# A change to a kernel

A Trainium2 kernel in raw Bass. Each change is traced through the code before it is run; then its result is given, and at the end why.

## The inputs

From the reference program:

~~~python
D_MODEL = 1024
BATCH = 1
SEQ = 512
DEPTH = 2
PLE_DIM = 256
HEAD_DIM = 64
SB_WIDTH = D_MODEL // 4
SB_HEADS = SB_WIDTH // HEAD_DIM
MLA_WIDTH = D_MODEL // 2
MLA_HEADS = MLA_WIDTH // HEAD_DIM
MLA_NOPE_DIM = 64
MLA_ROPE_DIM = 32
MLA_V_DIM = HEAD_DIM
MLA_Q_RANK = 384
MLA_KV_RANK = 256
CONV_WIDTH = D_MODEL // 4
CONV_K = 3
MIX_WIDTH = SB_WIDTH + MLA_WIDTH + CONV_WIDTH
IN_SIZES = (SB_WIDTH, SB_WIDTH, SB_WIDTH,
            MLA_Q_RANK, MLA_KV_RANK, MLA_ROPE_DIM,
            CONV_WIDTH, CONV_WIDTH, CONV_WIDTH)
IN_WIDTH = sum(IN_SIZES)
D_FF = 2816
Q_BLOCK = 128
ROPE_BASE = 10000.0
EPS = 1e-6
NEG_INF = -1e30
N_HEADS_A = 12
N_KV_A = 4
IDX_HEADS = 8
IDX_DIM = 64
IDX_ROPE_DIM = 32
TOPK_MAX = 256
DIL_PATTERNS = ((128, 1), (512, 4), (2048, 16))
HEADS_PER_DIL = 4
N_MEM_HEADS = 4
MEM_TOKENS = 256
D_FF_2 = ((8 * D_MODEL // 3 + 255) // 256) * 256
BLK = 128
ROPE_THETA = 10000.0
NEG = -1e30
A_IN = sum(A_SIZES)
B_IN = sum(B_SIZES)
def setup_inputs(seed=0):
    out = dict(first_inputs(seed))
    for name, value in second_inputs(seed + 1).items():
        if name != "x":
            out[name + "_2"] = value
    return out
def setup_inputs(seed=0):
    import zlib
    import numpy as np
    out = dict(_drawn_inputs(seed))
    spreads = {}
    factors = {'g_mla_q': 6.565,
     'g_mla_kv': 4.512,
     'g_ple_pre': 3.488,
     'l0_norm_mix_2': 7.922,
     'l0_norm_mem_2': 8.0,
     'l0_norm_ffn_2': 7.766,
     'l1_norm_mix_2': 8.0,
     'l1_norm_mem_2': 22.373,
     'l1_norm_ffn_2': 21.551}
    for name, (base, spread) in spreads.items():
        noise = np.random.default_rng([zlib.crc32(name.encode()), seed]).standard_normal(out[name].shape)
        drawn = base * np.exp(spread * noise) if base else spread * noise
        out[name] = __import__('jax').numpy.asarray(drawn.astype(out[name].dtype))
    for name, factor in factors.items():
        out[name] = (out[name] * factor).astype(out[name].dtype)
    return out
~~~

## The kernel

This version passes the check below. Parts that the changes do not touch are left out, as marked.

~~~python
from contextlib import ExitStack, contextmanager
from dataclasses import dataclass
import numpy as np
import concourse.bass as bass
from concourse import mybir
P = 128
D, S, DEPTH = 1024, 512, 2
KD = D // P
QB = S // P
PLE = 256
HD = 64
FF = 2816
KF = FF // P
# ... lines 14 to 26 left out
TILES = 8
# ... lines 28 to 31 left out
HALF = S // 2
HALF_K = KD // 2
EARLY_M = 4
EARLY_PIECES = 12
UP_PIECES, DOWN_PIECES = 2 * PLAIN, EARLY_PIECES + 3 * (KD - EARLY_M)
FFN_PIECES = UP_PIECES + DOWN_PIECES
FFNS = 2 * DEPTH + 2
RING = 4
# ... lines 40 to 46 left out
W_FFN0, W_MIX1, W_FFN1, W_FINAL, W_MEM0, W_MEM1, W_FIRST = range(0, 56, 8)
W_INV = 56
NW = W_INV + 3
C_ID, C_TRI, C_ONEN, C_PMLA, C_PFULL, C_PIDX = range(0, 6 * P, P)
# ... lines 51 to 57 left out
LOG_EXP = "natural_log_exp_and_others"
# ... lines 59 to 76 left out
    def full(self, s, k=1):
        self.items[s.name] = self.items.get(s.name, 0) + k
        return self._value(s) + self.credit.get(s.name, 0)
# ... lines 80 to 98 left out
def program(nc, A, trips):
# ... lines 100 to 106 left out
    def sb(name, shape, dt=F32, offset=None):
        n = int(np.prod(shape[1:])) * (2 if dt == BF16 else 4)
        o = region(-(-n // 32) * 32) if offset is None else offset
        return nc.alloc_sbuf_tensor_at(name, list(shape), dt, offset=o)
    KB, LINE = 1024, 128
    X = sb("X", [P, KD, S])
    HHo, HLo = region(16 * KB), region(16 * KB)
    HH = sb("HH", [P, KD, S], F32R, offset=HHo)
    HL = sb("HL", [P, KD, S], F32R, offset=HLo)
    slot_at = [region(8 * KB) for _ in range(RING)]
    RS = sb("RS", [P, S])
    RYo = region(2 * KB)
    RY = sb("RY", [P, S], offset=RYo)
    YSS = sb("YSS", [P, S])
# ... lines 121 to 128 left out
    Y = sb("Y", [P, KD, S], offset=Yo)
# ... lines 130 to 133 left out
    VALL = sb("VALL", [P, DEPTH * NV + NW])
# ... lines 135 to 146 left out
    raw = [sb(f"raw{j}", [P, TILES * P], offset=o) for j, o in enumerate(slot_at)]
    WL = [sb(f"WL{j}", [P, TILES * P], F32R, offset=o) for j, o in enumerate(slot_at)]
    WH = [sb(f"WH{j}", [P, TILES * P], F32R, offset=o + 4 * KB) for j, o in enumerate(slot_at)]
    HID = sb("HID", [P, KF, S], offset=ar)
    HIDL = sb("HIDL", [P, KF, S], F32R, offset=ar)
# ... lines 152 to 170 left out
    VT = sb("VT", [P, 3, QB, 4 * HD], offset=ar + 76 * KB)
# ... lines 172 to 177 left out
    XM = sb("XM", [P, 2, QB, 2 * 4 * QB], offset=ar + 44 * KB + 1856)
# ... lines 179 to 181 left out
    OL = {"dil": sb("OLb", [P, KD // 2, S], F32R, offset=ar + 64 * KB), "mla": HL}
    OL["dsa"] = sb("OLa", [P, KD, S], F32R, offset=ar + 24 * KB)
    OH["mem_dil"], OL["mem_dil"] = OH["dil"], OL["dil"]
    PH = sb("PH", [P, 2, S], F32R, offset=HHo + 12 * KB)
    PL = sb("PL", [P, 2, S], F32R, offset=HLo + 12 * KB)
    PRAW = sb("PRAW", [P, 2, S], offset=HLo + 8 * KB)
# ... lines 188 to 193 stand in the diff
    SBE = [sb("SBE0", [P, 2, S], offset=SQo), sb("SBE1", [P, 2, S], offset=ar + 52 * KB)]
    SBL = sb("SBL", [P, 2, 10 * P], offset=Yo)
    SBW = sb("SBW", [P, 2, 10 * P], offset=HHo + 4 * KB)
    POSI = sb("POSI", [P, S], I32, offset=HLo)
    POSF = sb("POSF", [P, S], offset=HLo + 2 * KB)
    ARG = sb("ARG", [P, 2, S], offset=HLo + 4 * KB)
    newF = sb("newF", [P, 2, S], offset=HHo)
# ... lines 201 to 207 stand in the diff
        return ctx.enter_context(nc.semaphore(name))
    landed = [sem(f"w_landed{j}") for j in range(RING + 4)]
    a_in, c_in, b_in, a2_in, d_in, ac_in = map(sem, ("a_in", "c_in", "b_in", "a2_in", "d_in", "ac_in"))
    sum_ready, part_hi, part_lo, part_used = map(sem, ("sum_ready", "part_hi", "part_lo", "part_used"))
    seeded, left_read, quad_scaled, quad_silu, quad_done = map(sem, ("seeded", "left_read", "quad_scaled", "quad_silu", "quad_done"))
# ... lines 213 to 219 stand in the diff
    vec_in, cf_in, consts_in = sem("vec_in"), sem("cf_in"), sem("consts_in")
    consts_ok = sem("consts_ok")
    dve_step = sem("dve_step")
    act_step = sem("act_step")
    x_ready, x_held = sem("x_ready"), sem("x_held")
    hh_ready, hl_ready = sem("hh_ready"), sem("hl_ready")
    sq_ready, sq_used = sem("sq_ready"), sem("sq_used", 2)
    xs_ready, xsum_ready = sem("xs_ready"), sem("xsum_ready")
    xms_ready = sem("xms_ready")
    rs_ready, ry_ready = sem("rs_ready"), sem("ry_ready")
    ysq_ready, yss_step, out_free = sem("ysq_ready"), sem("yss_step"), sem("out_free", 2)
    ms_ready = sem("ms_ready")
    half_out, half_sq, half_ms, half_ry = map(sem, ("half_out", "half_sq", "half_ms", "half_ry"))
# ... lines 233 to 239 stand in the diff
    sbo_ready = sem("sbo_ready")
    cv_ready = sem("cv_ready")
# ... lines 242 to 247 left out
    s_ready, nm_ready, p_exp, p_norm, pt_ready, pv_done = map(sem, ("s_ready", "nm_ready", "p_exp", "p_norm", "pt_ready", "pv_done"))
    pt_done = sem("pt_done", 2)
    part_done = sem("part_done")
    lg_ready, lr_ready, lr_used = sem("lg_ready"), sem("lr_ready"), sem("lr_used", 4)
# ... lines 252 to 258 stand in the diff
    pos_in, tab_saved = sem("pos_in"), sem("tab_saved")
    tab_arg, tab_ok = sem("tab_arg"), sem("tab_ok")
    out_done = sem("out_done")
    saved = {k: nc.dram_tensor(f"table_{k}", (P, 2, S), F32, kind="Internal").ap() for k in "FI"}
    ident, tri, onen = cf[:, C_ID:C_ID + P], cf[:, C_TRI:C_TRI + P], cf[:, C_ONEN:C_ONEN + P]
    W_AT = DEPTH * NV
    w_col = lambda c: VALL[:, W_AT + c:W_AT + c + 1]
# ... lines 266 to 336 left out
    def heads_out(t, bank, which, group):
        end, size, c, b = out_groups(which)[group]
        if b is None:
            return t[which][:, c], bank
        return t[which][:, c:c + 3, b * P:(b + 1) * P], bank[:, 0:3 * P].rearrange("p (c n) -> p c n", c=3)
    def ended_group(which, pairs_done):
        ends = [g[0] for g in out_groups(which)]
# ... lines 344 to 350 stand in the diff
        return (PA, PB)[(pair + (which == "mla")) % 2]
    def score_bank(which, i):
# ... lines 353 to 393 left out
    PART_SLOTS = (8, 0, 1, 9, 2, 10, 3)
# ... lines 395 to 426 left out
    def _(sp):
        n = Counts(sp, credit, trips)
        turn = 0
        def load(j, lag, into=landed):
            v = n.room(piece_used)
            sp.wait_ge(piece_used, v + (AHEAD - lag))
            sp.dma_start(raw[j][:], A["w"][bass.ds(v - 1, 1)].rearrange("a p n -> p (a n)")).then_inc(into[j], 16)
        def ring(pieces, lag=RING):
            nonlocal turn
            for _ in range(pieces):
                load(turn % RING, lag)
                turn += 1
        def rounds(pieces):
            with n.loop(pieces // RING):
                ring(RING)
        def border():
            ring(RING)
            load(RING, RING + 1)
            load(RING + 1, RING + 2)
# ... lines 446 to 456 stand in the diff
                load(SPARE, 3)
                used = (2, 3, 5)
            else:
                ring(RING + 2)
# ... lines 461 to 463 left out
            plain = n.now(piece_used) - UP_PIECES
            a, c, b, a2 = (raw[slots[i]][:] for i in (0, 1, 3, 4))
            v = n.room(pair_index)
            sp.wait_ge(piece_used, plain + used[0])
            part(a, v, 0, a_in)
            sp.wait_ge(piece_used, plain + used[1])
            part(c, v, 1, c_in)
            sp.wait_ge(piece_used, plain + used[2])
# ... lines 472 to 474 left out
            with n.loop(PAIRS - 1):
                v = n.room(pair_index)
                sp.wait_ge(part_used, n.full(part_used))
                part(a, v, 0, a_in)
                sp.wait_ge(part_lo, n.full(part_lo, 4))
                n.full(part_lo, PRODUCTS - 4)
                part(DX, v, 2, d_in)
                sp.wait_ge(part_used, n.full(part_used))
                part(c, v, 1, c_in)
                sp.wait_ge(part_used, n.full(part_used, 2))
                part(b, v, 3, b_in)
                sp.wait_ge(part_used, n.full(part_used))
# ... lines 487 to 489 left out
            turn = 0
            for j, products in enumerate((2, 1, 2, 2)):
                sp.wait_ge(part_used, n.full(part_used, products))
                sp.nop(nofuse=True)
                load(j, RING, down_in)
# ... lines 495 to 502 stand in the diff
            rounds(KD)
            ffn()
# ... lines 505 to 508 left out
        ffn(False)
        rounds(IN_DIL + 4 + KD // 2)
        ffn(False)
        for k in range(KD):
            sp.wait_ge(yb_ready, DEPTH * KD + k + 1)
            sp.dma_start(A["out"][k], Y[:, k]).then_inc(out_done, 16)
        sp.wait_ge(out_done, 16 * KD)
    @block.gpsimd
    def _(pool):
        n = Counts(pool, credit, trips)
        pool.memset(zero[:], 0.0).then_inc(w_hi, 1)
        pool.wait_ge(w_hi, n.full(w_hi))
        turn = 0
        def split(j, tiles):
            w = tiles * P
            pool.wait_ge(landed[j], n.full(landed[j], 16))
            pool.tensor_tensor(WH[j][:, 0:w], raw[j][:, 0:w], zero[:, 0:1].broadcast_to([P, w]), ALU.subtract).then_inc(w_hi, 1)
            pool.wait_ge(w_hi, n.full(w_hi))
            pool.tensor_tensor(WL[j][:, 0:w], raw[j][:, 0:w], WH[j][:, 0:w], ALU.subtract).then_inc(w_split, 1)
        def ring(pieces, tiles=TILES):
            nonlocal turn
            for _ in range(pieces):
                split(turn % RING, tiles)
                turn += 1
# ... lines 533 to 535 left out
        def border():
            ring(RING)
            pool.wait_ge(hl_ready, n.full(hl_ready, 6))
# ... lines 539 to 541 left out
        def add_to(slot, v, j, s):
            pool.dma_start(raw[slot][:], A["ws"][bass.ds((v - 1) * 4 + j, 1)].rearrange("a p n -> p (a n)"), accum_op=ALU.add).then_inc(s, 16)
        def sums(slots, first):
# ... lines 545 to 547 left out
            pool.tensor_tensor(raw[slots[1]][:], raw[slots[1]][:], DX, ALU.add).then_inc(sum_ready, 1)
            pool.wait_ge(sum_ready, n.full(sum_ready))
            if not first:
                pool.wait_ge(part_used, n.full(part_used, 3))
            pool.wait_ge(a_in, n.full(a_in, 16))
            pool.tensor_tensor(raw[slots[2]][:], raw[slots[1]][:], raw[slots[0]][:], ALU.add).then_inc(sum_ready, 1)
            pool.wait_ge(sum_ready, n.full(sum_ready))
            if not first:
                pool.wait_ge(part_used, n.full(part_used, 3))
                n.full(part_used)
            pool.wait_ge(b_in, n.full(b_in, 16))
            pool.tensor_tensor(raw[slots[5]][:], raw[slots[2]][:], raw[slots[3]][:], ALU.add).then_inc(sum_ready, 1)
            n.full(sum_ready)
# ... lines 561 to 571 stand in the diff
                split(SPARE + 1, TILES)
                split(RING - 1, TILES)
                split(SPARE, TILES)
                pool.wait_ge(piece_used, n.full(piece_used, 4))
                n.full(piece_used, FFN_PIECES - 4)
            else:
                n.full(hl_ready, KD)
                ring(RING + 2)
                split(SPARE, TILES)
                split(SPARE + 1, TILES)
                pool.wait_ge(piece_used, n.full(piece_used, 6))
                n.full(piece_used, FFN_PIECES - 6)
            sums(slots, True)
            with n.loop(PAIRS - 1):
# ... lines 586 to 593 stand in the diff
            rounds(KD)
            n.full(piece_used, IN_A + MH + KD)
            ffn()
            n.full(piece_used, 2 + KD)
            ring(RING)
            split(RING, TILES)
            split(RING + 1, TILES)
            n.full(hl_ready, KD)
            ring(RING)
        border()
        rounds(12)
        pool.wait_ge(ch_ready, n.now(ch_ready) + DEPTH * (KQ + KKV) + KD)
        for half in (slice(0, 4), slice(4, 8)):
            pool.tensor_tensor(NL[:, half], NRAW[:, half], NH[:, half], ALU.subtract).then_inc(cl_ready, 4)
# ... lines 608 to 620 left out
    def _(pe):
# ... lines 622 to 624 left out
        def next_slot():
            nonlocal taken
            taken += 1
            return (taken - 1) % RING
        def piece(slot, out, hi, lo, tiles, start=True, stop=True, cols=(0, P), first_tile=0, done=piece_used):
            for t in range(tiles):
# ... lines 631 to 633 left out
                mm = pe.matmul(out, WH[slot][:, w], lo[:, t], start=False, stop=stop and t == tiles - 1)
            if done is not None:
                mm.then_inc(done, 1)
        def chunk_high(slot, out, k, skip=False):
            w = slice(k * P, (k + 1) * P)
            pe.matmul(out, WH[slot][:, w], HH[:, k], start=k == 0, stop=False, skip_group_check=skip)
            pe.matmul(out, WL[slot][:, w], HH[:, k], start=False, stop=False, skip_group_check=skip)
        def chunk_low(slot, out, k, skip=False):
            mm = pe.matmul(out, WH[slot][:, k * P:(k + 1) * P], HL[:, k], start=False, stop=k == KD - 1, skip_group_check=skip)
            if k == KD - 1:
                mm.then_inc(piece_used, 1)
# ... lines 645 to 648 left out
        def first_four(outs, fill=0):
# ... lines 650 to 672 left out
        def first_four_by_halves(outs):
# ... lines 674 to 703 left out
            pe.wait_ge(hl_ready, n.full(hl_ready))
            for s, o in two + third:
                chunk_low(s, o, 1, True)
            for k in range(2, KD):
                pe.wait_ge(hh_ready, n.full(hh_ready))
# ... lines 709 to 712 left out
                pe.wait_ge(hl_ready, n.full(hl_ready))
# ... lines 714 to 717 left out
        def first_two_by_chunk(outs):
            two = [(next_slot(), out) for out in outs]
            pe.wait_ge(w_split, n.full(w_split, 2))
            for k in range(KD):
                pe.wait_ge(hh_ready, n.full(hh_ready))
                for slot, out in two:
                    chunk_high(slot, out, k)
                pe.wait_ge(hl_ready, n.full(hl_ready))
                for slot, out in two:
                    chunk_low(slot, out, k)
        def whole(out, slot=None):
            slot = next_slot() if slot is None else slot
            pe.wait_ge(w_split, n.full(w_split))
            piece(slot, out, HH, HL, KD)
        def whole_around_mean_square(out, slot):
            pe.wait_ge(w_split, n.full(w_split))
# ... lines 734 to 753 stand in the diff
                pe.wait_ge(part_lo, n.full(part_lo, 2 if i == 3 else 1))
            slot = slots[i]
            for half in range(2):
                o = out[:, tokens_of(half)]
                for k in range(HALF_K):
                    w = slice((half * HALF_K + k) * P, (half * HALF_K + k + 1) * P)
                    pe.matmul(o, WH[slot][:, w], hi[:, k], start=start and half == 0 and k == 0, stop=False, skip_group_check=True)
                    pe.matmul(o, WL[slot][:, w], hi[:, k], start=False, stop=False, skip_group_check=True)
                    mm = pe.matmul(o, WH[slot][:, w], lo[:, k], start=False, stop=half == 1 and k == HALF_K - 1, skip_group_check=True)
            mm.then_inc(part_used, 1)
        def pair(p, slots, first=False):
            def sums_split():
                if first:
# ... lines 767 to 784 left out
        def ffn(normed=True, first=False, after_heads=False, by_halves=False):
            nonlocal taken
            slots = PART_SLOTS
            assert taken % RING == 0
            if normed:
                outs = (gate_bank(0), up_bank(0), gate_bank(1), up_bank(1))
                if first:
                    first_by_piece(outs)
                elif after_heads:
                    first_four_by_halves(outs)
                else:
                    first_four(outs, BORDER_FILL)
# ... lines 797 to 801 left out
                if first:
                    keep_clock(MS_Y, S)
                elif after_heads:
# ... lines 805 to 811 stand in the diff
                    whole(up_bank(m))
                pe.wait_ge(gu_free, n.room(gu_free))
# ... lines 814 to 817 left out
            pair(0, slots, first=True)
            pe.wait_ge(gu_free, n.room(gu_free))
            pair(1, slots)
            with n.loop((PAIRS - 3) // 2):
                for p in range(2):
                    pe.wait_ge(quad_done, n.full(quad_done, 4))
                    pair(p, slots)
# ... lines 825 to 829 left out
            for ks in EARLY_K:
                pe.wait_ge(down_lo, n.full(down_lo))
                slot = next_slot()
                for j, k in enumerate(ks):
                    pe.wait_ge(hid_ready, hid + k + 1)
                    for m in range(EARLY_M):
# ... lines 836 to 838 left out
                        mm = pe.matmul(down_bank(m), WH[slot][:, w], HIDL[:, k], start=False, stop=k == KF - 1)
                mm.then_inc(piece_used, 1)
            pe.wait_ge(quad_done, n.full(quad_done, 4))
            for m in range(KD):
# ... lines 843 to 847 left out
                for q, tiles in enumerate(DOWN):
                    pe.wait_ge(down_lo, n.full(down_lo))
                    if by_halves and m == KD - 1:
                        slot, hi, lo = next_slot(), HIDH[:, 8 * q:], HIDL[:, 8 * q:]
                        mm = half_piece(slot, 0, hi, lo, range(tiles), q == 0, q == 2)
                        if q == 2:
                            mm.then_inc(half_out, 1)
                        mm = half_piece(slot, 1, hi, lo, range(tiles), q == 0, q == 2, q == 2)
# ... lines 856 to 860 left out
        def half_piece(slot, half, hi, lo, order, start=True, stop=True, mean_square=False, late={}):
            out, tokens = LAST[half], tokens_of(half)
            for i, t in enumerate(order):
# ... lines 864 to 870 left out
                mm = pe.matmul(out, WH[slot][:, w], lo[:, t, tokens], start=False, stop=stop and i == len(order) - 1)
# ... lines 872 to 972 left out
        def stick_breaking_and_latent_heads():
# ... lines 974 to 986 left out
            def r(i):
                c, b, x = SB_UNITS[i]
                pe.wait_ge(zsp_ready, n.full(zsp_ready))
                for k in range(b, QB):
                    o = sb_bank(i)[:, (k - b) * P:]
                    at = slice(sb_at(k), sb_at(k) + sb_w(k))
                    mm = pe.matmul(o, tri if k == b else onen, SBL[:, x, at], start=False, stop=k == QB - 1, skip_group_check=True)
                mm.then_inc(e_ready, 1)
            def pv(c):
                pe.wait_ge(w_ready, w_base + 2 * QB * (c + 1))
                pe.wait_ge(vt_done, n.now(vt_done))
                for b in range(QB):
                    for x in range(2):
                        h = 2 * c + x
                        mm = pe.matmul(PD[64 * x:64 * x + 64, c, b * P:S], VT[:, 0, b, h * HD:(h + 1) * HD],
# ... lines 1002 to 1052 left out
        def turn(which):
# ... lines 1054 to 1056 left out
        def rotate(ropes, first=0):
# ... lines 1058 to 1060 left out
        def dil_scores():
# ... lines 1062 to 1065 left out
            for j, (c, b) in enumerate(DIL_PAIRS):
# ... lines 1067 to 1077 left out
                for x in range(2):
                    pe.matmul(dil_bank(j, x)[:, dil_first(b):2 * P], identb[:], mb[:, M_BAND + dil_first(b):M_CAUSAL + P],
                              start=False, stop=True, skip_group_check=True)
                    mm = pe.matmul(dil_bank(j, x)[:, 2 * P:S], identb[:], mb[:, M_CAUSAL:M_DIL16 + P],
# ... lines 1082 to 1085 left out
        def dil_exchange():
            pe.wait_ge(xm_ready, n.full(xm_ready))
            for layout, at in ((0, E_TO_STEP), (1, E_TO_BLOCK)):
                mm = pe.matmul(MS_X[:, layout * P:(layout + 1) * P], exch[:, at:at + P], XM[:, layout].rearrange("p r n -> p (r n)"),
                               start=layout == 0, stop=layout == 1, skip_group_check=True)
            mm.then_inc(x_got, 1)
        def dil_weigh():
            base, out_base = n.now(pt_done), n.now(ol_ready)
            turns, weighed = 0, 0
            for j in range(len(DIL_PAIRS) + 2):
# ... lines 1096 to 1104 left out
                if j >= 2:
# ... lines 1106 to 1111 left out
                    for i in sorted(range(len(blocks)), key=lambda i: (blocks[i][1], blocks[i][0])):
# ... lines 1113 to 1115 left out
                        mm = pe.matmul(PD[64 * x:64 * x + 64, c, cols], v, PRT["dil"][:, at:at + P], start=b == 0 and k == 1,
# ... lines 1117 to 1120 left out
        def attend(which, last_sums=None):
# ... lines 1122 to 1127 left out
            def scores(j):
# ... lines 1129 to 1139 left out
                for s in range(last + 1):
                    for x, (h, q, segs, values, cols) in enumerate(pairs[j]):
                        qa, key, mask, at_mask, at_key, w = (q, *segs[s]) if q is not None else segs[s]
                        mm = pe.matmul(score_bank(which, 2 * j + x)[:, at_key:at_key + w], qa, key, start=s == 0,
                                       stop=s == last and mask is None, skip_group_check=True)
                for x, (h, q, segs, values, cols) in enumerate(pairs[j]):
                    for seg in segs:
                        mask, at_mask = seg[-4], seg[-3]
                        if mask is not None:
                            mm = pe.matmul(score_bank(which, 2 * j + x)[:, at_mask:at_mask + mask.shape[-1]], identb[:], mask,
# ... lines 1150 to 1163 left out
            def weigh(j):
# ... lines 1165 to 1174 left out
                for b in range(blocks):
                    for x, (h, q, segs, values, cols) in enumerate(pairs[j]):
                        o = PD[64 * x:64 * x + 64, group % 2, cols]
                        mm = pe.matmul(o, values[b], turned(which, j, x * blocks + b), start=b == 0, stop=b == blocks - 1,
# ... lines 1179 to 1197 left out
        def heads_piece(which, slot, out, first_tile=0, done=piece_used):
            order, late = OUT_ORDER[which]
            for i, t in enumerate(order):
# ... lines 1201 to 1205 left out
                mm = pe.matmul(out, WH[slot][:, w], OL[which][:, t], start=False, stop=t == order[-1])
            mm.then_inc(done, 1)
        def out_projection(which, normed=True):
# ... lines 1209 to 1239 left out
        def project_dsa():
# ... lines 1241 to 1288 left out
                if p - INDEX < 8:
                    rotate_chunk(p - INDEX)
# ... lines 1291 to 1297 stand in the diff
            ropes = rope_list("dil")
            for p in range(4, IN_DIL):
# ... lines 1300 to 1305 left out
        def memory_heads():
            pe.wait_ge(ch_ready, n.full(ch_ready, KD))
            pe.wait_ge(cl_ready, n.full(cl_ready, KD))
            for c in range(4):
                pe.wait_ge(pj_done, n.room(pj_done))
                pe.wait_ge(w_split, n.full(w_split))
                piece(next_slot(), PA[:, c % 2, 0:MEM], NH, NL, KD)
        for layer in range(DEPTH):
# ... lines 1314 to 1326 left out
        for kind in ("dsa", "dil"):
# ... lines 1328 to 1341 left out
            else:
                pe.wait_ge(pt_done, n.now(pt_done))
                for m in range(KD):
                    output_room(False)
                    if m % 2 == 0:
                        pe.wait_ge(w_split, n.full(w_split))
# ... lines 1348 to 1354 stand in the diff
        def load(dst, src, s):
            act.dma_start(dst, src).then_inc(s, 16)
# ... lines 1357 to 1363 stand in the diff
        def tables_for(what):
            act.nop(nofuse=True)
            if what == LOG_EXP:
                act.preload_act_table_set(what)
            else:
                act.preload_act_table(what)
        def rstd(src, out, size, ready, extra=0.0, w=S):
            act.activation(out[:, 0:w], src[:, 0:w], ACT.Ln, scale=-1.0 / size, bias=epsc[:, 0:1]).then_inc(act_step, 1)
            act.wait_ge(act_step, n.full(act_step))
            act.activation(out[:, 0:w], out[:, 0:w], ACT.Exp, scale=-0.5, bias=0.0 if not extra else lnsc[:, 0:1]).then_inc(ready, 1)
        def embed(m):
            done = piece_used if m % 4 == 3 else part_done
            act.wait_ge(done, n.full(done))
            act.activation(PROJ[:, m], em_bank(m), ACT.Copy).then_inc(em_done, 1)
        def full(k, gain):
            act.activation(BF[:, k], X[:, k], ACT.Copy, scale=gain(k)).then_inc(bf_ready, 1)
        def pre_norm(gain, embedding=False, plain=False, before_ffn=False, down_high=None):
            for k in range(KD):
                if down_high is not None and k in DOWN_AHEAD:
                    down_high(DOWN_AHEAD[k])
                act.wait_ge(x_ready, n.full(x_ready))
                if gain is not None:
# ... lines 1386 to 1398 stand in the diff
            for k in range(KD):
                if k % 2 == 0:
                    act.wait_ge(x_in[k // 2], 16)
                if k >= 4:
                    act.wait_ge(hl_ready, k - 3)
                act.activation(x_bank(k), X[:, k], ACT.Copy).then_inc(x_held, 1)
                act.activation(HH[:, k], X[:, k], ACT.Copy, scale=gain(k)).then_inc(hh_ready, 1)
            for k in range(KD):
                act.activation(Y[:, k], X[:, k], ACT.Square).then_inc(xs_ready, 1)
            for k in range(KD):
                full(k, gain)
            act.wait_ge(xms_ready, n.full(xms_ready))
            rstd(MS_X, RS, D, rs_ready)
        def residual_by_halves(gain, pieces, before_ffn=False):
            first, second = tokens_of(0), tokens_of(1)
            def high_half(k, tokens, s):
                act.activation(HH[:, k, tokens], X[:, k, tokens], ACT.Copy, scale=gain(k)).then_inc(s, 1)
            def square(k):
                act.activation(Y[:, k], X[:, k], ACT.Square).then_inc(xs_ready, 1)
# ... lines 1418 to 1421 left out
            act.activation(SQ[:, 1, second], LAST[1], ACT.Square).then_inc(ysq_ready, 1)
# ... lines 1423 to 1444 left out
        def residual(gain, embedding=False, before_ffn=False):
# ... lines 1446 to 1458 left out
        def ffn(normed=True, layer=None):
            tables_for(ACT.Silu)
            slots = PART_SLOTS
# ... lines 1462 to 1671 left out
        def attend(which):
# ... lines 1673 to 1685 left out
            def copy_turned(j):
                nonlocal turns
                slots = turned_slots(which)
                if j >= slots:
                    act.wait_ge(pv_done, used_base + j - slots + 1)
                if which == "mla" and j == 1:
                    act.wait_ge(ol_ready, low_base + 4)
                for g, m in groups(pair_blocks(pairs[j])):
                    at = j % slots * 2 * S + g * P
                    act.wait_ge(pt_ready, n.full(pt_ready))
                    act.activation(PRT[which][:, at:at + m * P], PC[:, turns % 2, 0:m * P], ACT.Copy).then_inc(pt_done, 1)
                    turns += 1
            for j in range(len(pairs) + late + weighed_late):
# ... lines 1699 to 1707 left out
                group = ended_group(which, finished)
                if group is not None:
                    act.wait_ge(pv_done, used_base + finished)
# ... lines 1711 to 1716 stand in the diff
        for at_layer[0] in range(DEPTH):
            ffn()
            residual_by_halves(lambda k: v_col(V_PRE_MIX + k), 3)
            n.full(piece_used, IN_A)
            act.wait_ge(pj_done, n.full(pj_done, 6))
            squares([PROJ[:, C_CQ + c] for c in range(KQ)], MS_Y, QR, RY, extra=1.0)
            squares([PROJ[:, C_CQ + KQ + c] for c in range(KKV)], MS_X, KVR, YSS)
            for c in range(KQ + KKV):
                act.activation(CH[:, c], PROJ[:, C_CQ + c], ACT.Copy, scale=v_col(V_MQ + c)).then_inc(ch_ready, 1)
# ... lines 1726 to 1736 left out
            for m in range(KD + 1):
# ... lines 1738 to 1741 left out
                if m > 0:
                    act.wait_ge(yb_ready, n.full(yb_ready))
# ... lines 1744 to 1750 left out
        for kind in ("dsa", "dil"):
# ... lines 1752 to 1759 left out
            def memory_high(k):
                gain = w_col((W_MEM0 if kind == "dsa" else W_MEM1) + k)
# ... lines 1762 to 1793 left out
    def _(dve):
# ... lines 1795 to 1827 left out
        def residual_by_halves(post, gain, scratch):
# ... lines 1829 to 1860 left out
            for k in range(2, KD):
# ... lines 1862 to 1869 left out
                dve.tensor_tensor(X[:, k], X[:, k], scratch, ALU.add).then_inc(x_ready, 1)
# ... lines 1871 to 1873 left out
            low_part(KD - 1, gain)
            add_pair_of_squares(6, 2)
            dve.wait_ge(dve_step, n.now(dve_step))
            dve.tensor_tensor(Y[:, 0], Y[:, 0], Y[:, 1], ALU.add).then_inc(xsum_ready, 1)
        def add_pair_of_squares(at, more):
            dve.wait_ge(xs_ready, n.full(xs_ready, more))
            dve.wait_ge(dve_step, n.now(dve_step))
            dve.tensor_tensor(Y[:, 0:2], Y[:, 0:2], Y[:, at:at + 2], ALU.add).then_inc(dve_step, 1)
            n.full(dve_step)
        def sum_squares():
            dve.wait_ge(xs_ready, n.full(xs_ready, KD))
            step(dve.tensor_tensor(Y[:, 0:4], Y[:, 0:4], Y[:, 4:8], ALU.add))
            step(dve.tensor_tensor(Y[:, 0:2], Y[:, 0:2], Y[:, 2:4], ALU.add))
# ... lines 1887 to 1899 stand in the diff
                    ins.then_inc(xsum_ready, 1)
            def low_and_square(k):
                if gain is not None:
                    low_part(k, gain)
                sum_square(k)
            for m in range(KD):
                if down_low is not None and m in DOWN_AHEAD:
                    down_low(DOWN_AHEAD[m])
                if early_bank is not None and m < EARLY_M:
# ... lines 1909 to 1915 left out
                dve.tensor_tensor(X[:, m], X[:, m], bank, ALU.add).then_inc(x_ready, 1)
# ... lines 1917 to 1920 left out
        def add_squares(m):
            dve.wait_ge(ysq_ready, n.full(ysq_ready, 2 if m == 1 else 1))
            dve.tensor_tensor(YSS[:], SQ[:, 0] if m == 1 else YSS[:], SQ[:, m % 2], ALU.add).then_inc(yss_step, 1)
            dve.wait_ge(yss_step, n.full(yss_step))
        def ffn(normed=True, embedding=False):
            dve.wait_ge(rs_ready, n.full(rs_ready))
            slots = PART_SLOTS
# ... lines 1928 to 1958 left out
            def scale(bank, half, sign):
                by = RS[:, tokens_of(half)].unsqueeze(1).broadcast_to([P, 2, HALF])
# ... lines 1961 to 2151 left out
        def turn(ropes, bank=None, first=0):
# ... lines 2153 to 2318 left out
        def selection_steps(count):
            nonlocal selected
            for _ in range(min(count, len(SELECTION) - selected)):
                selection_step(*SELECTION[selected])
                selected += 1
        def angle(inv, tab, t):
            x, y = ARG[:, 0], ARG[:, 1]
            quarter, shift = ((0.25, np.pi / 2), (0.0, 0.0))[t]
            step(dve.tensor_scalar(x, POSF[:], w_col(W_INV + inv), None, ALU.mult))
            step(dve.tensor_scalar(y, x, 1.0 / TWO_PI, quarter, ALU.mult, ALU.add))
            step(dve.tensor_scalar(y, y, ROUND, None, ALU.add))
            step(dve.tensor_scalar(y, y, ROUND, None, ALU.subtract))
            for part in (PI_A, PI_B, PI_C):
                step(dve.scalar_tensor_tensor(out=x, in0=y, scalar=-part, in1=x, op0=ALU.mult, op1=ALU.add))
# ... lines 2333 to 2339 stand in the diff
            dve.wait_ge(hh_ready, n.full(hh_ready))
            dve.scalar_tensor_tensor(out=HL[:, k], in0=x_bank(k), scalar=w_col(W_FIRST + k), in1=HH[:, k],
                                     op0=ALU.mult, op1=ALU.subtract).then_inc(hl_ready, 1)
            n.full(hl_ready)
# ... lines 2344 to 2351 left out
        for layer in range(DEPTH):
# ... lines 2353 to 2389 left out
        for kind in ("dsa", "dil"):
# ... lines 2391 to 2430 left out
            else:
# ... lines 2432 to 2441 left out
                for p in range(8, IN_DIL):
                    take(kind, p)
                    g, c = p // 6, p % 6
                    if g < 3 and c >= 4:
                        turn(ropes[4 * g + 2 * (c - 4):4 * g + 2 * (c - 4) + 2])
# ... lines 2447 to 2453 left out
                dil_rest()
            plain_residual((1, 1) if kind == "dsa" else (0, 1), lambda k: w_col((W_FFN0 if kind == "dsa" else W_FFN1) + k))
# ... lines 2456 to 2464 stand in the diff
    cf[k, C_ID + k] = 1
    cf[:, C_TRI:C_TRI + P] = -(k[:, None] >= k[None, :]).astype(np.float32)
    cf[:, C_ONEN:C_ONEN + P] = -1
    inv = np.zeros((P, 3), np.float32)
    for col, (c, starts, half) in enumerate(((C_PMLA, (0, 32, 64, 96), ROPE // 2), (C_PFULL, (0, 64), HD // 2), (C_PIDX, (0, 64), 16))):
# ... lines 2470 to 2489 left out
def weight_stream(a):
# ... lines 2491 to 2500 left out
    def ffn(gate, up, down):
        nonlocal ffns
        for m in range(PLAIN):
            put(tiles(gate, m))
            put(tiles(up, m))
        for p in range(PAIRS):
            m = PLAIN + p
            for j, (block, k) in enumerate(((m, 0), (m + PAIRS, 0), (m + PAIRS, HALF_K), (m, HALF_K))):
                for half, w in enumerate((gate, up)):
                    pairs[ffns, p, j, :, half * HALF_K:(half + 1) * HALF_K] = tiles(w, block)[:, k:k + HALF_K]
        ffns += 1
        early = [tiles(down, m) for m in range(EARLY_M)]
        for ks in [(0,)] + [(k, k + 1) for k in range(1, KF - 1, 2)] + [(KF - 1,)]:
            put(*[t[:, k:k + 1] for k in ks for t in early])
        for m in range(EARLY_M, KD):
            t = tiles(down, m)
            for q in range(3):
                put(t[:, 8 * q:8 * q + DOWN[q]])
# ... lines 2519 to 2596 left out
def build(nc, arrays, trips):
    A = {k: nc.dram_tensor(f"in_{k}", v.shape, mybir.dt.from_np(v.dtype), kind="ExternalInput").ap() for k, v in arrays.items()}
    A["out"] = nc.dram_tensor("out_0", (KD, P, S), F32, kind="ExternalOutput").ap()
# ... lines 2600 to 2605 left out
    for _ in range(2):
# ... lines 2607 to 2611 left out
~~~

## The check

Each version is built for the chip and then run in the instruction-level simulator with its race detector on. The run must end, and the outputs must be finite and agree with the reference within bounds. A version can fail by a data race, a semaphore race, a deadlock, NaN or inf, wrong values, a read of memory that it has not written, or a refusal by the build. The simulator fills memory that was never written with NaN and refuses most reads of bytes that still belong to an earlier tile.

## Change 1, to the kernel above

~~~diff
--- before.py
+++ after.py
@@ -188,6 +188,7 @@
     NRAW = sb("NRAW", [P, KD, MEM], offset=Yo)
     PR = sb("PR", [P, 8 * S], offset=Yo)
     PR2 = sb("PR2", [P, 8 * S], offset=HLo)
+    SCALED = sb("SCALED", [P, KD, S], offset=HLo)
     PRM = sb("PRM", [P, 8 * MEM], offset=SQo)
     PRT = {"mla": sb("PRTa", [P, 4 * S], offset=SQo)}
     PRT["dsa"] = PRT["dil"] = PRT["mem_dil"] = sb("PRTb", [P, 8 * S], offset=HHo)
@@ -201,7 +202,7 @@
     newI = sb("newI", [P, 2, S], offset=HHo + 4 * KB)
     PA, PB, PC, PD = (ctx.enter_context(nc.psum_tensor(f"ps{x}", [P, 2, S], F32)) for x in "ABCD")
     MS_Y, MS_X = PD[:, 0], PD[:, 1]
-    x_square = lambda k: Y[:, 0] if k == 0 else (PA[:, 1], MS_Y)[k % 2]
+    x_square = lambda k: Y[:, 0] if k == 0 else YSS[:] if k == KD - 1 else (PA[:, 1], MS_Y)[k % 2]
     credit = {}
     def sem(name, start=0):
         credit[name] = start
@@ -213,7 +214,7 @@
     down_in = [sem(f"down_in{j}") for j in range(RING)]
     down_hi, down_lo = sem("down_hi"), sem("down_lo")
     bf_ready, tf_ready, th_ready, tl_ready = map(sem, ("bf_ready", "tf_ready", "th_ready", "tl_ready"))
-    w_hi = sem("w_hi")
+    w_hi, warm, first_hi, first_lo = map(sem, ("w_hi", "warm", "first_hi", "first_lo"))
     w_split = sem("w_split")
     piece_used = sem("piece_used", AHEAD)
     x_in = [sem(f"x_in{k}") for k in range(4)]
@@ -233,7 +234,7 @@
     half_x, half_hh, half_hl = map(sem, ("half_x", "half_hh", "half_hl"))
     gs_ready, sg_ready, hidh_ready, hid_ready = map(sem, ("gs_ready", "sg_ready", "hidh_ready", "hid_ready"))
     gu_free = sem("gu_free")
-    yb_ready = sem("yb_ready")
+    yb_ready, final_scaled = sem("yb_ready"), sem("final_scaled")
     pj_done = sem("pj_done", 2)
     vt_ready, vt_done = sem("vt_ready"), sem("vt_done", 2)
     z_ready, zl_ready, zsp_ready, e_ready, w_ready = map(sem, ("z_ready", "zl_ready", "zsp_ready", "e_ready", "w_ready"))
@@ -252,7 +253,7 @@
     sel_ready, mask_ready = sem("sel_ready"), sem("mask_ready")
     xm_ready, x_got, x_taken, xd_ready, xe_ready = map(sem, ("xm_ready", "x_got", "x_taken", "xd_ready", "xe_ready"))
     dil_norm = sem("dil_norm")
-    qs_taken = sem("qs_taken")
+    qs_taken, last_square = sem("qs_taken"), sem("last_square")
     p_in, p_ready = sem("p_in"), sem("p_ready")
     em_done = sem("em_done")
     mem_in, late_in = sem("mem_in"), sem("late_in")
@@ -344,7 +345,8 @@
         return ends.index(pairs_done) if pairs_done in ends else None
     def ahead_of(which):
         return 2, 3, 1 if which == "mla" else 2
-    BORDER_FILL = 3 * S
+    BORDER_FILL, WARM = 3 * S, 4
+    OUT_STEPS = ((0, 2), (2, 2), (4, 2), (6, 1), (7, 1))
     START_FILL = {"dsa": 2 * S}
     EXCHANGE_FILL = 2 * S
     def score_banks(which, pair):
@@ -446,11 +448,17 @@
             ring(RING, RING + 2)
         def part(to, v, j, s):
             sp.dma_start(to, A["ws"][bass.ds((v - 1) * 4 + j, 1)].rearrange("a p n -> p (a n)")).then_inc(s, 16)
-        def ffn(normed=True):
+        def ffn(normed=True, first=False):
             nonlocal turn
             slots = PART_SLOTS
             if normed:
-                ring(RING)
+                if first:
+                    ring(1)
+                    for k in (2, 6):
+                        sp.dma_start(X[:, k:k + 2], A["x"][:, k:k + 2]).then_inc(x_in[k // 2], 16)
+                    ring(RING - 1)
+                else:
+                    ring(RING)
                 load(SPARE, RING + 1)
                 load(SPARE + 1, RING + 2)
                 load(RING - 1, 3)
@@ -495,8 +503,8 @@
             with n.loop(DOWN_PIECES // RING - 1):
                 for j in range(RING):
                     load(j, RING, down_in)
-        for _ in range(DEPTH):
-            ffn()
+        for layer in range(DEPTH):
+            ffn(first=layer == 0)
             border()
             rounds(8)
             rounds(MH)
@@ -561,11 +569,14 @@
             pool.wait_ge(a2_in, n.full(a2_in, 16))
             add_to(slots[4], v, 1, ac_in)
             n.full(ac_in, 16)
-        def ffn(normed=True):
+        def ffn(normed=True, first=False):
             nonlocal turn
             slots = PART_SLOTS
             if normed:
-                ring(RING)
+                if first:
+                    n.full(landed[0], 16)
+                    turn = 1
+                ring(RING - turn)
                 pool.wait_ge(hl_ready, n.full(hl_ready, 6))
                 n.full(hl_ready, 2)
                 split(SPARE, TILES)
@@ -586,8 +597,8 @@
                 sums(slots, False)
             n.full(part_used, PRODUCTS)
             turn = 0
-        for _ in range(DEPTH):
-            ffn()
+        for layer in range(DEPTH):
+            ffn(first=layer == 0)
             border()
             rounds(12)
             rounds(MH, KQ + KKV)
@@ -734,20 +745,38 @@
             piece(slot, out, HH, HL, KD // 2, stop=False, done=None)
             mean_square_x()
             piece(slot, out, HH[:, KD // 2:], HL[:, KD // 2:], KD // 2, start=False, first_tile=KD // 2)
-        def mean_square_x():
+        def mean_square_x(plain=False):
             pe.wait_ge(cf_in, 16)
             pe.wait_ge(xsum_ready, n.full(xsum_ready))
-            pe.matmul(MS_X, onen, Y[:, 0], start=True, stop=True).then_inc(xms_ready, 1)
+            mm = pe.matmul(MS_X, onen, Y[:, 0], start=True, stop=not plain)
+            if plain:
+                pe.wait_ge(last_square, n.full(last_square))
+                mm = pe.matmul(MS_X, onen, YSS[:], start=False, stop=True)
+            mm.then_inc(xms_ready, 1)
         def first_by_piece(outs):
-            for i, out in enumerate(outs):
-                slot = next_slot()
+            slots = [next_slot() for _ in outs]
+            def second(k):
+                if k == 0:
+                    pe.wait_ge(w_split, n.full(w_split))
+                chunk_high(slots[1], outs[1], k)
+                chunk_low(slots[1], outs[1], k)
+            pe.wait_ge(warm, 1)
+            for _ in range(WARM):
+                pe.matmul(PB[:, 1], YSS[:, 0:P], YSS[:], start=True, stop=True)
+            pe.wait_ge(first_lo, 1)
+            for k in range(KD):
+                pe.wait_ge(hh_ready, n.full(hh_ready))
+                chunk_high(slots[0], outs[0], k)
+                if k >= 3:
+                    second(k - 3)
+                pe.wait_ge(hl_ready, n.full(hl_ready))
+                chunk_low(slots[0], outs[0], k)
+            for k in range(KD - 3, KD):
+                second(k)
+            for slot, out in zip(slots[2:], outs[2:]):
                 pe.wait_ge(w_split, n.full(w_split))
                 for k in range(KD):
-                    if i == 0:
-                        pe.wait_ge(hh_ready, n.full(hh_ready))
                     chunk_high(slot, out, k)
-                    if i == 0:
-                        pe.wait_ge(hl_ready, n.full(hl_ready))
                     chunk_low(slot, out, k)
         def product(i, slots, out, start, hi, lo):
             if i != 6:
@@ -805,7 +834,7 @@
                     pe.matmul(MS_Y, identb[:], mb[:], start=True, stop=True)
             else:
                 first_two_by_chunk((gate_bank(0), up_bank(0)))
-                mean_square_x()
+                mean_square_x(plain=True)
                 pe.matmul(MS_Y, identb[:], mb[:], start=True, stop=True)
                 for m in (1, 2):
                     whole(gate_bank(m))
@@ -1291,7 +1320,7 @@
             pe.wait_ge(lr_used, used + len(LOGITS))
         def project_dil():
             first_two_by_chunk((PB[:, 0], PB[:, 1]))
-            mean_square_x()
+            mean_square_x(plain=True)
             whole(PA[:, 0])
             whole(PA[:, 1])
             n.room(pj_done, 4)
@@ -1348,7 +1377,7 @@
                         held = next_slot()
                     heads_piece("dil", held, PC[:, m % 2], 4 * (m % 2), piece_used if m % 2 else part_done)
             ffn(False)
-        mean_square_x()
+        mean_square_x(plain=True)
     @block.scalar
     def _(act):
         n = Counts(act, credit, trips)
@@ -1357,7 +1386,7 @@
         act.sem_inc(out_free, 2)
         act.sem_inc(vt_done, 2)
         load(VALL[:], A["vec"], vec_in)
-        for k in range(0, KD, 2):
+        for k in (0, 4):
             load(X[:, k:k + 2], A["x"][:, k:k + 2], x_in[k // 2])
         load(cf[:], A["cf"], cf_in)
         load(MRAW[:], A["mask"], consts_in)
@@ -1386,13 +1415,14 @@
                     act.activation(HH[:, k], X[:, k], ACT.Copy, scale=gain(k)).then_inc(hh_ready, 1)
                 if plain and 3 <= k:
                     act.wait_ge(qs_taken, n.full(qs_taken))
-                act.activation(x_square(k) if plain else Y[:, k], X[:, k], ACT.Square).then_inc(xs_ready, 1)
+                act.activation(x_square(k) if plain else Y[:, k], X[:, k], ACT.Square).then_inc(
+                    last_square if plain and k == KD - 1 else xs_ready, 1)
+                if plain and gain is None:
+                    act.activation(SCALED[:, k], X[:, k], ACT.Copy, scale=w_col(W_FINAL + k)).then_inc(final_scaled, 1)
                 if before_ffn:
                     full(k, gain)
                 if embedding and k + 2 < KD:
                     embed(k + 2)
-            if plain:
-                n.full(qs_taken)
             act.wait_ge(xms_ready, n.full(xms_ready))
             rstd(MS_X, RS, D, rs_ready)
         def input_norm(gain):
@@ -1711,6 +1741,9 @@
                     out, bank = heads_out(OH, PD[:, group % 2], which, group)
                     act.activation(out, bank, ACT.Copy).then_inc(oh_ready, 1)
             n.full(pv_done, len(pairs))
+        tables_for(LOG_EXP)
+        act.wait_ge(landed[0], n.full(landed[0], 16))
+        act.activation(WH[0][:], raw[0][:], ACT.Copy).then_inc(first_hi, 1)
         act.wait_ge(vec_in, 16)
         act.wait_ge(consts_ok, 1)
         input_norm(lambda k: w_col(W_FIRST + k))
@@ -1887,13 +1920,15 @@
             dve.tensor_tensor(Y[:, 0], Y[:, 0], Y[:, 1], ALU.add).then_inc(xsum_ready, 1)
         def plain_residual(per, gain, early_bank=None, down_low=None):
             def sum_square(k):
+                if k == KD - 1:
+                    return
                 dve.wait_ge(xs_ready, n.full(xs_ready))
                 if k == 0:
                     return
                 if k > 1:
                     dve.wait_ge(qs_taken, n.now(qs_taken))
                 ins = dve.tensor_tensor(Y[:, 0], Y[:, 0], x_square(k), ALU.add)
-                if k < KD - 1:
+                if k < KD - 2:
                     ins.then_inc(qs_taken, 1)
                     n.full(qs_taken)
                 else:
@@ -2333,7 +2368,10 @@
             step(dve.tensor_scalar(x, x, float(shift), 3.14159250, ALU.add, ALU.min))
             dve.tensor_scalar(tab[:, t], x, -3.14159250, None, ALU.max).then_inc(tab_arg, 1)
             dve.wait_ge(tab_arg, n.full(tab_arg))
+        dve.memset(YSS[:], 0.0).then_inc(warm, 1)
         dve.memset(epsc[:], EPS).then_inc(consts_ok, 1)
+        dve.wait_ge(first_hi, 1)
+        dve.tensor_tensor(WL[0][:], raw[0][:], WH[0][:], ALU.subtract).then_inc(first_lo, 1)
         dve.wait_ge(vec_in, 16)
         for k in range(KD):
             dve.wait_ge(x_held, n.full(x_held))
@@ -2456,9 +2494,10 @@
             down_low = ffn(False)
             plain_residual((3, 3), (lambda k: w_col(W_MIX1 + k)) if kind == "dsa" else None, down_bank, down_low)
         dve.wait_ge(rs_ready, n.full(rs_ready))
-        for k in range(KD):
-            dve.scalar_tensor_tensor(out=Y[:, k], in0=X[:, k], scalar=w_col(W_FINAL + k), in1=RS[:],
-                                     op0=ALU.mult, op1=ALU.mult).then_inc(yb_ready, 1)
+        dve.wait_ge(final_scaled, n.full(final_scaled, KD))
+        for k, w in OUT_STEPS:
+            by = RS[:].unsqueeze(1).broadcast_to([P, w, S])
+            dve.tensor_tensor(Y[:, k:k + w], SCALED[:, k:k + w], by, ALU.mult).then_inc(yb_ready, w)
 def constants():
     cf = np.zeros((P, NC_F), np.float32)
     k = np.arange(P)
~~~

### Trace

1. Hunks in order.
 - SCALED: new name at HLo, 16 KiB, the bytes of HL.
 - x_square(7) becomes YSS.
 - New semaphores: warm, first_hi, first_lo, final_scaled, last_square.
 - Constants WARM = 4 and OUT_STEPS.
 - SP `ffn(first)`: X chunk pairs 2 and 6 are loaded between ring pieces 0 and 1.
 - SP layer loop passes `first`.
 - Pool `ffn(first)`: skips slot 0 and sets `turn = 1`; `ring(RING)` becomes `ring(RING - turn)` for every normed call.
 - Pool layer loop passes `first`.
 - PE: `mean_square_x(plain)`, rewritten `first_by_piece`, three plain calls.
 - ACT: loads only X pairs 0 and 4, sends the last square to last_square, writes SCALED, drops one qs_taken count, makes WH[0].
 - DVE: sum_square stops at k = 6, memset of YSS, makes WL[0], final output in five multiplies.

2. Slot 0 at the start. ACT waits landed[0] at 16, copies raw[0] to WH[0] and increments first_hi. DVE waits `first_hi, 1` and writes WL[0] in place over raw[0]; ACT's read is complete by then. PE waits `first_lo, 1`, which also follows first_hi. The pool counts the landing with `n.full(landed[0], 16)`, so its next wait on slot 0 asks for the next load. ACT and DVE may both access SBUF, and the operands match in shape. Closed.

3. Warm-up. PE reads YSS after `warm` and writes PB[:, 1] with start=True. The next groups on PB come from the same engine and start afresh. Later YSS writers follow the first norm. Nothing printed contradicts this.

4. X loads. Pairs k = 0, 4 go on ACT and k = 2, 6 on SP, each to its own x_in[k // 2]. ACT waits each at 16. All four pairs are covered once. Closed.

5. qs_taken. DVE increments for k = 1..5, five times. ACT waits for k = 3..7, five times. Formerly there were six increments, with five waits plus the removed count. At k = 7 ACT's wait covers the fifth increment. xs_ready gets seven increments (k = 0..6) and DVE waits seven times. xsum_ready now fires at k = 6, with Y[:, 0] the sum of seven squares; PE adds YSS through the second matmul after last_square. The sum is linear, so the value is right. Closed.

6. SCALED. ACT writes it only when gain is None, after x_ready for each k. That follows down-projection results, which come after the last gate and up reads of HL on PE. DVE waits for final_scaled to gain 8. OUT_STEPS covers 2+2+2+1+1 = 8 chunks and increments yb_ready by w after each group, so SP's wait for DEPTH * KD + k + 1 still follows the write of chunk k. Closed.

7. Pool, first ffn. `turn = 1`, so `ring(RING - turn)` is ring(3). Inside ring, `split(turn % RING, tiles)` handles slots 1, 2, 3 and turn ends at 4. PE takes slot 0 through first_lo and waits w_split three times in `first_by_piece` (slots 1, 2, 3). The counts agree. The ffn ends with `turn = 0`.

8. Pool, second ffn of layer 0. Is turn 0 on entry? After the first ffn, turn = 0. Then `border()` runs `ring(RING)`, which adds 4. Then come `rounds(12)`, `rounds(MH, KQ + KKV)` and `rounds(KD)`. The pool's rounds is in the left-out lines 533 to 535, three lines. SP's printed rounds is also three: def, n.loop, `ring(RING)`. In that form each adds 4 per traced body. The printed reset is the `turn = 0` at the end of ffn. So turn is 4, 16 or another positive multiple of 4 at the plain `ffn()` after `rounds(KD)`.

9. Consequence. The call has first=False, so turn is left alone, and `ring(RING - turn)` is ring(0) or ring of a negative number. `for _ in range(pieces)` then runs no body. The old `ring(RING)` worked because `turn % RING` was 0. Now slots 0 to 3 are loaded by SP (`ring(RING)` in its else branch) but never split. The suspicion does not close, unless an unseen line resets turn after the last rounds.

10. What does the machine meet next? The pool waits for hl_ready to gain 6, then runs `split(SPARE)`, `split(SPARE + 1)`, `split(RING - 1)` and `split(SPARE)`. Each increments w_split, which carries no slot number. PE expects those increments to mean slots 0, 1, 2, 3. If its first wait covers two pieces, as `two` in first_two_by_chunk and `two + third` in the halves version suggest, the splits of SPARE and SPARE + 1 satisfy it. PE then reads WH[0] and WL[0].

11. Ordering of that read. WL[0] and raw[0] share one offset in slot_at. SP's DMA wrote raw[0] and increments landed[0], on which neither the pool nor PE now waits. The landing of SPARE is another DMA, and the Trainium skill's DMA page says completion is not FIFO per issuing engine: a later DMA's full semaphore says nothing about an earlier one. PE's read of WL[0] is therefore unordered with the DMA write: a data race. WH[0] would still hold the previous piece's high part.

12. Can a deadlock come sooner? The pool's third split waits on landed[3], already satisfied by the ring load. The fourth waits on the second SPARE load, which SP issues with lag 3, after PE has used pieces. If PE waits for four splits at once, or if a matmul that hl_ready depends on stands behind the w_split wait, everything stops. Lines 650 to 672 and 674 to 703 are left out, so that order cannot be fixed. Even past the race, PE would be four splits short over this ffn.

13. Weighing. Steps 2 to 7 close. The fault is in step 9: `ring(RING - turn)` skips four splits in every normed ffn after the first. The likely first symptom is PE's read of WL[0] against the unwaited DMA into raw[0]; a hang is the close alternative. The forecast is a data race in the second ffn of layer 0.

Verdict before the run: it fails with a data race (chance of passing: 8 in 100).

### Result

The version read memory that it had not written, or went out of bounds.

~~~text
RuntimeError: Attempt to read data for sbuf tensor WL0_79 (id: 36) accessed memory that's potentially conflicting with
  - raw0_68 (line 110, 
~~~

## Trying a fix

Step 9 found it: `ring(RING - turn)` skips four splits. The message's WL0_79 is WL[0], and raw0_68 is raw[0] at the same offset; PE reads bytes that the SP load last wrote. Line 110 belongs to raw0_68's allocation, and the rest is cut.

~~~diff
--- before.py
+++ after.py
@@ -577,5 +577,5 @@
                     n.full(landed[0], 16)
                     turn = 1
-                ring(RING - turn)
+                ring(RING - 1 if first else RING)
                 pool.wait_ge(hl_ready, n.full(hl_ready, 6))
                 n.full(hl_ready, 2)
~~~

The first call still splits slots 1, 2 and 3, with slot 0 made by ACT and DVE. Every later normed call again splits four slots, starting at a multiple of RING, so each load is followed by its own split and PE's `w_split` counts match. No count or space is added. The remaining risk is a second fault in the warm-up banks, `SCALED` or the new square sum, whose hidden neighbours the first failure may have masked. Chance of passing: 84 in 100.

The patched version passed the check.

The run confirms that restoring the four splits removes the refused read. It did not test the new warm-up, `SCALED` or the square sum apart, and the patched version was not run on a chip. The patch cures the fault, adds no extra order and gives up nothing of the change. That later calls start at a multiple of `RING` rests on the left-out `rounds`; PE as the reader is likely, not printed.

## Why change 1 failed

The deciding rule is the check's: it refuses most reads of bytes that still belong to another tile, even when the accesses are ordered. `raw[0]` and `WL[0]` share one offset, so a landed piece becomes a `WL[0]` only through an in-place subtraction: for a piece loaded by SP's `ring`, the one in `split`, or for the very first piece the same one on DVE. Before the change, `ring(RING)` protected these lines: it always made four splits and used `turn` only modulo `RING`, so any multiple of 4 gave slots 0 to 3 in order. By the code a chip would be harmed too (not run): the low product would use unsplit weights, and `WH[0]` would hold an older piece's high part.

The trace in hindsight. Steps 8 and 10 hold, and with step 9's loop count they reached the cause. Step 9's "never split" is too wide for slot 3: `split(RING - 1, TILES)` is still called and, as step 12 says, its wait is met by the ring load. Slots 0 to 2 get no split. Step 11 went wrong in naming the symptom: "PE's read of WL[0] is therefore unordered with the DMA write: a data race". It took the missing wait on `landed[0]` as what the checker meets first, and did not ask whose bytes `WL[0]` holds once the DMA has landed. With the same `offset=o` and no split of this piece, the read is refused even when the DMA finished long before. Step 11 also cites the Trainium skill's DMA page too broadly: the page gives the case of a later DMA on one engine after an earlier one on sixteen, while both loads here span 128 partitions. It is true that neither the pool nor PE waits on `landed[0]` here, but the ownership fault needs no missing order, so step 13 should have weighed it. The hang of step 12 was not met first. The patched version issues the four splits, so it has neither the missing wait of step 11 nor the shortage of step 12.

To carry over. When a loop count is made from a running cursor, evaluate it at every later call, not only the call the change was written for. If a skipped in-place conversion leaves bytes under an aliased name and the read is ordered after the write, forecast the checker's refusal of the read, not a race.
